# A change to a kernel

A Trainium2 kernel in Tile. Each change is traced through the code before it is run; then its result is given, and at the end why.

## The inputs

From the reference program:

~~~python
D_MODEL = 2048
BATCH = 1
SEQ = 256
DEPTH = 1
PLE_DIM = 256
D_FF = 5632
RET_HEADS = 8
RET_DK = 128
RET_DV = 256
RET_CHUNK = 128
RET_THETA = 10000.0
ATT_HEADS = 16
ATT_KV_HEADS = 4
ATT_DH = 64
WINDOW = 128
ATT_BLOCK = 128
ROPE_THETA = 500000.0
ROPE_DIMS = ATT_DH // 4
LN_EPS = 1e-5
GN_EPS = 1e-5
RET_QK = RET_HEADS * RET_DK
RET_V = RET_HEADS * RET_DV
ATT_Q = ATT_HEADS * ATT_DH
ATT_KV = ATT_KV_HEADS * ATT_DH
IN_SIZES = (RET_QK, RET_QK, RET_V, RET_V, ATT_Q, ATT_KV, ATT_KV, D_MODEL, D_MODEL)
D_IN = sum(IN_SIZES)
SPLIT_POINTS = tuple(int(v) for v in np.cumsum(IN_SIZES)[:-1])
kernel_name = "hybrid_retention_swa_sink_macaron_deepnorm"
_drawn_inputs = setup_inputs
def setup_inputs(seed: int = 0) -> dict:
    key = jax.random.key(seed)
    ks = jax.random.split(key, 20)
    f32 = jnp.float32
    beta = (8.0 * DEPTH) ** -0.25
    def nrm(k, shape, scale):
        return jax.random.normal(k, shape, f32) * scale
    x = jax.random.normal(ks[0], (BATCH, SEQ, D_MODEL), f32)
    p = jax.random.normal(ks[1], (DEPTH, BATCH, SEQ, PLE_DIM), f32)
    offset = jax.random.randint(ks[2], (BATCH, 1), 0, 4096, dtype=jnp.int32)
    positions = offset + jnp.arange(SEQ, dtype=jnp.int32)[None, :]
    ln_g = 1.0 + nrm(ks[3], (DEPTH, 4, D_MODEL), 0.02)
    ln_b = nrm(ks[4], (DEPTH, 4, D_MODEL), 0.02)
    w_ffn1_gu = nrm(ks[5], (DEPTH, D_MODEL, 2 * D_FF), D_MODEL ** -0.5)
    w_ffn1_down = nrm(ks[6], (DEPTH, D_FF, D_MODEL), beta * D_FF ** -0.5)
    w_in = nrm(ks[7], (DEPTH, D_MODEL, D_IN), D_MODEL ** -0.5)
    ret_gn_g = 1.0 + nrm(ks[8], (DEPTH, RET_V), 0.02)
    att_sinks = nrm(ks[9], (DEPTH, ATT_HEADS), 1.0)
    w_ret_out = nrm(ks[10], (DEPTH, RET_V, D_MODEL), RET_V ** -0.5)
    w_att_out = nrm(ks[11], (DEPTH, ATT_Q, D_MODEL), ATT_Q ** -0.5)
    w_mix_out = nrm(ks[12], (DEPTH, D_MODEL, D_MODEL), beta * D_MODEL ** -0.5)
    w_ffn2_gu = nrm(ks[13], (DEPTH, D_MODEL, 2 * D_FF), D_MODEL ** -0.5)
    w_ffn2_down = nrm(ks[14], (DEPTH, D_FF, D_MODEL), beta * D_FF ** -0.5)
    w_ple_gate = nrm(ks[15], (DEPTH, D_MODEL, D_MODEL), D_MODEL ** -0.5)
    w_ple_proj = nrm(ks[16], (DEPTH, PLE_DIM, D_MODEL), beta * PLE_DIM ** -0.5)
    return {"x": x, "p": p, "positions": positions, "ln_g": ln_g, "ln_b": ln_b,
            "w_ffn1_gu": w_ffn1_gu, "w_ffn1_down": w_ffn1_down, "w_in": w_in,
            "ret_gn_g": ret_gn_g, "att_sinks": att_sinks, "w_ret_out": w_ret_out,
            "w_att_out": w_att_out, "w_mix_out": w_mix_out, "w_ffn2_gu": w_ffn2_gu,
            "w_ffn2_down": w_ffn2_down, "w_ple_gate": w_ple_gate, "w_ple_proj": w_ple_proj}
def setup_inputs(seed=0):
    import zlib
    import numpy as np
    out = dict(_drawn_inputs(seed))
    spreads = {}
    factors = {}
    for name, (base, spread) in spreads.items():
        noise = np.random.default_rng([zlib.crc32(name.encode()), seed]).standard_normal(out[name].shape)
        drawn = base * np.exp(spread * noise) if base else spread * noise
        out[name] = __import__('jax').numpy.asarray(drawn.astype(out[name].dtype))
    for name, factor in factors.items():
        out[name] = (out[name] * factor).astype(out[name].dtype)
    return out
~~~

## The kernel

This version passes the check below. Parts that the changes do not touch are left out, as marked.

~~~python
from contextlib import ExitStack
import concourse.bass as bass
import concourse.tile as tile
from concourse import mybir
from concourse._compat import with_exitstack
from concourse.masks import make_identity
F32 = mybir.dt.float32
F32R = mybir.dt.float32r
I32 = mybir.dt.int32
U16 = mybir.dt.uint16
AF = mybir.ActivationFunctionType
ALU = mybir.AluOpType
PSUM = bass.MemoryType.PSUM
P = 128
S = 256
D = 2048
FF = 5632
HR, DK, DV = 8, 128, 256
HA, HKV, DH = 16, 4, 64
# ... lines 20 to 23 left out
KD = D // P
# ... lines 25 to 33 left out
SEVEN = (0, 1, 2, 3)
# ... lines 35 to 49 left out
def layer(ctx: ExitStack, tc: tile.TileContext, io):
# ... lines 51 to 53 left out
    big = ctx.enter_context(tc.tile_pool(name="big", bufs=1))
    slots = ctx.enter_context(tc.tile_pool(name="slots", bufs=SLOTS))
    small = ctx.enter_context(tc.tile_pool(name="small", bufs=3))
    dram = ctx.enter_context(tc.tile_pool(name="dram", bufs=1, space=bass.MemoryType.DRAM))
    psum = ctx.enter_context(tc.tile_pool(name="psum", bufs=8, space=PSUM))
    def bank(name):
        return psum.tile([P, 512], F32, tag="ps", name=name)
    def banks(name):
        return [bank(name + str(j)) for j in range(2)]
    def slot(shape, dt, name):
        return slots.tile(shape, dt, tag="slot", name=name)
# ... lines 65 to 68 left out
        name, at = key[0], key[1:]
# ... lines 70 to 105 left out
        loads, makes, keeps, time = 1, 2, 2, 12
# ... lines 107 to 118 left out
        loads, makes, keeps, time = 1, 1, 2, 0
# ... lines 120 to 129 left out
        loads, makes, keeps, time = 0, 1, 2, 12
# ... lines 131 to 141 left out
        at, time = len(plan), 0
# ... lines 143 to 145 left out
        if ahead and any(isinstance(u, Seven) for u in plan[at - 12 : at + 1]):
# ... lines 147 to 150 left out
    class Turn:
# ... lines 152 to 154 left out
        def part(self, hs=(0, 1)):
            of_src = self.src.bitcast(U16).rearrange("p a (n h) -> p h a n", h=2)
            if hs[0] == 0:
                self.words = slot([P, 2, self.a, self.b * P], U16, "w" + self.name)
            for h in hs:
                act.copy(self.words[:, h], of_src[:, h])
# ... lines 161 to 165 left out
        def join(self, dst, hs=(0, 1)):
            of_dst = dst.bitcast(U16).rearrange("p b (a n h) -> p h a b n", a=self.a, h=2)
            for h in hs:
                act.copy(of_dst[:, h], self.moved[:, h])
        def join_rows(self, dst):
            of_dst = dst.bitcast(U16).rearrange("p a (n h) -> p h a n", h=2)
            for h in range(2):
                act.copy(of_dst[:, h], self.moved[:, h].rearrange("p a b n -> p a (b n)"))
    class Seven:
        loads, makes, keeps, time = 2, 6, 7, 21
# ... lines 176 to 179 left out
        def make(self):
# ... lines 181 to 183 left out
            u, v = (slot([P, 2, 512], F32, w + nm) for w in "uv")
            def shaped(x):
                return x.rearrange("p (g n) -> p g n", g=2) if a.paired else x
            t1, t3, t2, t4 = (shaped(x) for x in (u[:, 0], u[:, 1], v[:, 0], v[:, 1]))
            both = slot([P, 2, 512], F32R, "b" + nm)
            self.b22 = both[:, 0], both[:, 1]
            def part(name):
                hi, lo = (slot([P, 2, 512], F32R, w + name + nm) for w in "hl")
                return hi, lo, [(hi[:, e], lo[:, e]) for e in range(2)]
            a.make_hi()
            self.b11, self.b21 = a.columns(0), a.columns(1)
            act.copy(a.hi, a.raw)
            act.copy(shaped(both[:, 0]), b22)
            dve.tensor_tensor(t3, b12, b22, ALU.add)
            dve.tensor_tensor(t1, b11, b12, ALU.add)
            weave()
            uh, ul, (self.t1, self.t3) = part("u")
            aside()
            act.copy(uh, u)
            dve.tensor_tensor(t2, b11, t3, ALU.add)
            weave()
            dve.tensor_tensor(a.lo, a.raw, a.hi, ALU.subtract)
            weave()
            dve.tensor_tensor(t4, t2, b21, ALU.add)
            weave()
            vh, vl, (self.t2, self.t4) = part("v")
            aside()
            act.copy(vh, v)
            dve.tensor_tensor(shaped(both[:, 1]), b22, shaped(both[:, 0]), ALU.subtract)
            weave()
            dve.tensor_tensor(ul, u, uh, ALU.subtract)
            weave()
            dve.tensor_tensor(vl, v, vh, ALU.subtract)
    woven, beside = [], []
    def weave():
        if woven:
            woven.pop(0)()
    def weave_all():
        while woven:
            woven.pop(0)()
    def aside():
        if beside:
            beside.pop(0)()
    def aside_all():
        while beside:
            beside.pop(0)()
    put_by_sums = {}
    class Prepared:
        loads, makes, keeps, time = 6, 3, 7, 21
        def __init__(self, key, other):
            self.key, self.other = key, other
        def load(self):
# ... lines 236 to 239 left out
            for w, v in zip(("hu", "lu", "hv", "lv"), put_by_sums.pop(self.key)):
                t = slot([P, 2, 512], F32R, w + self.a.name)
                sync.dma_start(t.bitcast(F32), v)
                self.sums.append(t)
        def make(self):
# ... lines 245 to 249 left out
            both = slot([P, 2, 512], F32R, "b" + a.name)
            self.b22 = both[:, 0], both[:, 1]
            split(*(both[:, e].rearrange("p (g n) -> p g n", g=2) for e in range(2)), self.b)
            uh, ul, vh, vl = self.sums
            self.t1, self.t3 = ((uh[:, e], ul[:, e]) for e in range(2))
            self.t2, self.t4 = ((vh[:, e], vl[:, e]) for e in range(2))
    def sums_ahead(items, wait, every):
        def pause():
            for _ in range(every):
                yield
        pairs = [[Chunk(k) for k in items[0]]]
        for _ in range(wait):
            yield
# ... lines 263 to 292 stand in the diff
        while True:
            queued = sum(u.time for u in ready)
            left = room["slots"] - room["used"]
            wanted = must and not ready or not room["quiet"] and queued < room["ahead"]
            if loaded and wanted and loaded[0].makes <= left:
                make_next()
# ... lines 299 to 301 left out
            if plan and queued < room["far"] and plan[0].loads + first.makes <= left:
                u = plan.pop(0)
                u.load()
                room["used"] += u.loads
                loaded.append(u)
                continue
            return
    def make_next():
        u = loaded.pop(0)
        assert u.makes <= room["slots"] - room["used"]
        u.make()
        room["used"] += u.keeps - u.loads
        if u.time:
            ready.append(u)
    def take(key):
        while not ready:
            fill(True)
        u = ready.pop(0)
        assert u.key == key, (u.key, key)
# ... lines 321 to 327 left out
    def slots_for_weights(n, ahead=45, far=90):
        room.update(slots=n, ahead=ahead, far=far)
    def quiet(on):
        room["quiet"] = on
    side = []
    lazy, slow = [], []
    idle = lambda: None
    def run_side(n=1):
        for _ in range(n):
            if side:
                side.pop(0)()
        for jobs in (slow, lazy):
            if jobs and next(jobs[0], "end") == "end":
                jobs.pop(0)
# ... lines 342 to 360 left out
    def tokens_out(key, n_k, lhs, ps, n=512, before=None):
        nk = 1024 // n
        sums = [Sum(ps[t][:, :n], n_k) for t in range(2)]
        for c in range(n_k // nk):
            u = take(key + (c,))
            tokens_chunk(u.chunk, c * nk, lhs, sums, (0, 1), range(nk))
            done(u)
            run_side()
    def block_units(units, keys):
        for kind, p in units:
            if kind == "P":
                plan.extend(Single(keys(n, p)) for n in range(2))
            elif kind == "F":
                plan.append(Single(keys(0, p)))
                fold_at(FOLD_AHEAD[keys(1, p)[0]], keys(1, p))
            else:
                plan.append((Seven if kind == "S" else Prepared)(keys(0, p), keys(1, p)))
    def block(name, units, keys, lhs, forms, sums, fold, before=None):
        sevens = [p for kind, p in units if kind in "SD"]
        extra = []
        for j, (kind, p) in enumerate(units):
            if before is not None:
                before(j)
# ... lines 384 to 440 left out
    def units_of(order, sevens, ahead=()):
        sevens, ahead = list(sevens), list(ahead)
        plain = [p for p in range(KD // 2) if p not in sevens + ahead]
        of = {"S": sevens, "D": ahead, "P": plain, "F": plain}
        return [(kind, of[kind].pop(0)) for kind in order]
# ... lines 446 to 458 left out
    def plan_tokens(key, n_k, nk=2):
        for c in range(n_k // nk):
            plan.append(Single(key + (c,)))
    def paired_out(key, n_k, lhs, ps, before=None):
        sums = [Sum(ps[t], n_k) for t in range(2)]
        for c in range(n_k // 2):
            if before is not None and c % 2 == 0:
                before(c // 2)
            u = take(key + (c,))
            tokens_chunk(u.chunk, 2 * c, lhs, sums, (0, 1))
            done(u)
            run_side()
# ... lines 471 to 551 left out
        at = slice(k0 % 8 * P, (k0 % 8 + nk) * P)
# ... lines 553 to 555 left out
        at = slice(k0 % 8 * P, (k0 % 8 + nk) * P)
# ... lines 557 to 560 left out
    def ln_turn(y, t, i, new, k0, nk, keep=None):
        ps = bank(f"lnps{i}{t}{k0}").rearrange("p (a b) -> p a b", a=4)[:, :nk]
# ... lines 563 to 571 left out
    class Norm:
# ... lines 573 to 596 left out
        def more(self, t, c):
# ... lines 598 to 635 left out
        def run(self, steps, lhs, events, blks=(), calm=2):
            self.vectors = vectors.pop()
            table_of(AF.Sqrt)
            self.new = big.tile([P, KD, 512], F32R, tag="ht", name=f"ht{self.i}")
            per = len(steps) // len(self.cols)
            self.turned, events = [], list(events)
            def of_columns(t, j):
                if (j + 1) % per == 0 and (t or j + 1 < len(steps)):
                    if t:
                        self.behind.append(j // per)
# ... lines 646 to 650 left out
            assert not events
        def put_away(self):
            if self.away is not None:
                for c in range(4):
                    sync.dma_start(self.away[c], self.y[c])
        def first(self, steps, lhs, sums, events):
            kept, events = [], list(events)
            for j, (key, k0, n) in enumerate(steps):
                u = take(key)
                kept.append(u)
# ... lines 661 to 663 left out
            for j, (key, k0, n) in enumerate(steps):
# ... lines 665 to 667 left out
            assert not events and len(set(self.turned)) == 8
            self.put_away()
            table_of(AF.Silu if self.i < 2 else AF.Sigmoid)
# ... lines 671 to 679 left out
    def load_for_norm(i):
        vectors.append(ln_vectors(i))
        if i < 2:
            p_raws.append(slot([P, 2, S], F32, "praw"))
            sync.dma_start(p_raws[0], io["pT"])
    def make_for_norm():
        if p_raws:
            raw, pt = p_raws.pop(), slot([P, 2, 512], F32R, "pt")
            split(pt[:, :, :S], pt[:, :, S:], raw)
            p_parts.append(pt)
    def put_by(blks, between):
        pt = p_parts.pop()
        lhs = lambda k: (pt[:, k, :S], pt[:, k, S:])
        done_blks = []
        for j, blk in enumerate(blks):
            u = take(("w_pp", blk, 0))
            ps = banks(f"pp{blk}")
# ... lines 697 to 702 left out
            done_blks.append((blk, ps))
        for blk, ps in done_blks:
            v = slot([P, 2, 512], F32, f"pps{blk}")
            for t in range(2):
                act.copy(v[:, t], ps[t])
# ... lines 708 to 721 left out
    def load_constants():
        act.dma_start(cst, io["cst"])
        act.dma_start(mask, io["mask"])
        act.dma_start(gn, io["gn"])
        act.dma_start(sink, io["att_sinks"].broadcast_to([P, HA]))
    x_columns = [
        io["x"][0, :, c * 512 : (c + 1) * 512].rearrange("(t p) n -> p t n", t=2) for c in range(4)
    ]
    rows = {i: [dram.tile([P, 2, 512], F32, name=f"y{i}{c}") for c in range(4)] for i in range(2)}
    def rotary_tables():
        n_r, n_a = 64, 8
        w = slot([P, 1024], F32, "rot")
        rows, pos = w[:, 720 : 720 + n_r + n_a], w[:, 800:802]
# ... lines 735 to 743 stand in the diff
        yield
        act.copy(
            rows[:, :n_r].rearrange("p (q n) -> p q n", n=16), ps[:, :P].rearrange("p (q n) -> p q n", n=32)[..., :16]
        )
        act.copy(rows[:, n_r:], ps[:, P : P + n_a])
        dve.tensor_copy(pos, pos_i)
        yield
# ... lines 751 to 753 left out
        dve.tensor_scalar(n, n, MAGIC, None, ALU.subtract)
        dve.tensor_scalar(na, n, 1.0 / 2048.0, MAGIC, ALU.mult, ALU.add)
        dve.tensor_scalar(na, na, MAGIC, 2048.0, ALU.subtract, ALU.mult)
        dve.tensor_tensor(nb, n, na, ALU.subtract)
        yield
        for who, j in ((na, 0), (nb, 0), (na, 1), (nb, 1), (na, 2), (nb, 2), (na, 3)):
            dve.scalar_tensor_tensor(ang, who, -TWO_PI[j], ang, ALU.mult, ALU.add)
            if who is nb and j:
                yield
# ... lines 763 to 767 left out
        yield
        act.activation(nb, n, AF.Sin)
        act.activation(cs, na, AF.Sin)
        yield
# ... lines 772 to 776 left out
        for t in range(2):
            of_r = slice(t * 72, t * 72 + n_r)
            act.copy(
# ... lines 780 to 782 left out
            act.copy(sin_r[:, t], nb[:, of_r][:, None, :].broadcast_to([P, 4, n_r]))
        yield
        of_a = lambda v: v.rearrange("p (t n) -> p t n", t=2)[:, :, n_r:]
        for two in range(2):
            act.copy(cos_a[:, :, two * n_a : two * n_a + n_a], of_a(cs))
        act.copy(sin_a, of_a(nb))
        trig.extend((cos_r, table[:, 256:768].rearrange("p (q n) -> p q n", n=16), cos_a, sin_a))
        yield
    def gu_units(name, j):
        if j == 0:
            return [("P", p) for p in range(KD // 2)]
        if name == "f2" and j in AHEAD:
            plain = "P" if j < 4 else "F"
            if j % 2 and j > 1:
                return units_of(f"{plain}SDSSDSP", SEVEN, AHEAD[j])
            return units_of(*((f"P{plain}SDSDSP", SEVEN[:3]) if j % 2 else (f"P{plain}SSDSSP", SEVEN)), AHEAD[j])
        if j in FIVE[name]:
            return units_of("FSSFSSSP", SEVEN + (SEVEN_MORE,))
        order = "FFSSFSSP" if name == "f1" or j > 8 else "PFSSFSSP"
        return units_of(order, SEVEN[: order.count("S")])
    def gu_keys(name, j):
        return lambda n, p: (name + "_gu", j, n, p)
    def down_units(n_held):
# ... lines 806 to 808 left out
        for out, order in ((first, FIRST_DOWN), (second, SECOND_DOWN)):
            n = order.count("S")
            of = {"S": sevens[:n], "P": sorted(plain + sevens[n:], key=lambda p: (p in sevens, p))}
            of["F"] = of["P"]
            out += [(kind, of[kind].pop(0)) for kind in order]
            assert not of["S"] and not of["P"]
        return first, second[:-n_held], [p for _, p in second[-n_held:]]
    def down_keys(name, b):
        return lambda n, p: (name + "_down", 2 * b + n, p)
    def plan_ffn(name):
        for j in range(KF // 4):
            block_units(gu_units(name, j), gu_keys(name, j))
        first, second, held = down_units(HELD_PAIRS[name == "f2"])
        block_units(first, down_keys(name, 0))
        block_units(second, down_keys(name, 1))
        plan.extend(Single(down_keys(name, 1)(n, p)) for n in range(2) for p in held)
    def ffn(name, i, ht, norm, keep, residual, keepers, away):
        if i == 0:
            slots_for_weights(9)
        rhs = lambda k: (ht[:, k, :S], ht[:, k, S:])
        raws = {}
        made = {}
        def forms(p):
            return made[p // 2](p % 2)
# ... lines 833 to 870 left out
        for j in range(KF // 4):
# ... lines 872 to 880 left out
            got = []
# ... lines 882 to 891 left out
            def before(u, j=j, offset=KD // 2 - len(units)):
                u += offset
                if j == 0 and norm is None and u % 2 == 0:
                    first_chunk(u // 2)
                    if u == 6:
                        slots_for_weights(30)
                    if u == 2:
                        load_constants()
                if j == 0 and u == 7:
                    for g in sorted({p // 2 for p in SEVEN}):
                        hi, lo = (slot([P, 8, P], F32R, f"{name}f{w}{g}") for w in "hl")
                        made[g] = seven_forms(keep[g], hi, lo)
                    if FIVE["f1"] and name == "f1":
                        both = slot([P, 2, 4, P], F32R, "f1fm")
                        made[SEVEN_MORE // 2] = seven_forms(keep[SEVEN_MORE // 2][:, :2], both[:, 0], both[:, 1])
                    if name == "f2":
                        g = AHEAD[1][0] // 2
                        made[g] = forms_of([ht[:, 4 * g : 4 * g + 4, :]], f"{name}f{g}")
                if name == "f2" and j and u == 0:
                    slots_for_weights(AHEAD_SLOTS - j)
                if j == KF // 4 - 1 and u in (4, 6):
                    convert(u // 2 - 2)
            block(f"{name}{j}", units, gu_keys(name, j), rhs, forms, sums, lambda *a: got.extend(seven_common(*a)), before)
            if got:
                weave_all()
                gated(j, *got, pg, pu)
                continue
            v = slot([P, 2, 512], F32, f"{name}v{j}")
            for t in range(2):
                act.activation(v[:, t], pg[t], AF.Silu)
# ... lines 922 to 926 left out
        def others(n, ahead=45):
            slots_for_weights(SLOTS - 4 - n - (2 if lazy else 0), ahead, max(90, ahead + 12))
# ... lines 929 to 931 left out
        made = {}
        first, second, held = down_units(HELD_PAIRS[name == "f2"])
        n_of = {}
        for b, units in enumerate((first, second + [("P", p) for p in held])):
            s = sum(kind == "S" for kind, p in units)
            n_of[b] = {(t, n): KF - (2 * s if t and n else s) for t in range(2) for n in range(2)}
        def fold(b):
            def f(*a):
                e, w, z = seven_common(*a)
                def scaled(x, v):
                    dve.scalar_tensor_tensor(x, x, 2.0 * ALPHA, v, ALU.mult, ALU.add)
                woven.extend((
                    lambda: scaled(y[2 * b][:, 0], e[:, 0]),
                    lambda: scaled(y[2 * b][:, 1], w[:, 1]),
                    lambda: scaled(y[2 * b + 1], z),
                ))
            return f
        when = {}
        for at, (kind, p) in enumerate(first):
            if p // 2 > 1:
                when.setdefault(p // 2, max(0, at - LEAD))
        def before_unit(u):
            new = [g for g in when if when[g] == u]
            others(2 * KF // 4 - (KF // 4 - len(acts) - len(new)) + (2 if u >= 10 else 0))
            lows = [convert_high(g) for g in new]
# ... lines 957 to 959 left out
            if u % 2 == 0 and 2 <= u < 2 + 2 * len(SEVEN_DOWN):
                at = u // 2 - 1
                made[SEVEN_DOWN[at]] = seven_forms(
# ... lines 963 to 968 left out
        pn = [banks(f"{name}d{n}") for n in range(2)]
# ... lines 970 to 978 left out
        last = {}
        for at, (kind, p) in enumerate(second + [("P", p) for p in held]):
            last[p // 2] = at
        def before_unit(u):
            others(2 * sum(at >= u for at in last.values()) + (4 if u < 12 else 9), 45 if u < len(second) - 5 else last_ahead)
# ... lines 984 to 990 left out
        pt_ = [banks(f"{name}e{t}") for t in range(2)]
# ... lines 992 to 994 left out
        slots_for_weights(27, last_ahead, last_ahead + 24)
# ... lines 996 to 998 left out
        norm = Norm((2, 3), sums, combine, y, stats, i, 4 * LN_EPS, keepers, away, (0, 3))
        if i < 2:
            events = ((8, (0, 0)), (10, (0, 1)), (11, (0, 2)), (12, "make"), (12, "make"), (12, "sums"))
            norm.run(steps, lhs, events, (0, 1), 4)
        else:
            norm.run(steps, lhs, ((9, (0, 0)), (11, (0, 1))))
# ... lines 1005 to 1011 stand in the diff
    mix_keys = lambda n, p: ("w_mix", n, p)
# ... lines 1013 to 1028 stand in the diff
            plan_tokens(("w_att2", j), KD // 2)
        for b in range(2):
            block_units(RET_UNITS[b], ret_keys(b))
        block_units(MIX_UNITS, mix_keys)
        for blk in range(2, 4):
            plan_tokens(("w_mix", blk), KD)
    def later(n, job):
        for j in range(n):
            if len(side) <= j:
                side.append(idle)
        side.insert(n, job)
    def mixers(ht, norm, residual, keepers, away):
        rhs = lambda k: (ht[:, k, :S], ht[:, k, S:])
        rq, rk, aq = [], [], []
        made = {}
        forms = lambda p: made[p // 2](p % 2)
        sums_of, keep = {}, {}
        def forms_step(g, step):
            if step == 0:
                sums_of[g] = forms_sums(whole([ht[:, 4 * g : 4 * g + 4, :]], f"gaf{g}w"))
            else:
                hi, lo = (slot([P, 8, P], F32R, f"gaf{g}{w}") for w in "hl")
                made[g] = forms_split(sums_of.pop(g), hi, lo)
        def mixer_block(name, units, keys, lhs, before=None):
            ps = [banks(name + w) for w in "ab"]
            got = []
            block(
                name, units, keys, lhs, forms, block_sums(ps, units, KD), lambda *a: got.extend(seven_common(*a)), before
            )
            weave_all()
            e, w, z = got
            dve.tensor_tensor(e[:, 0], e[:, 0], ps[0][0], ALU.add)
            dve.tensor_tensor(e[:, 1], w[:, 1], ps[1][0], ALU.add)
            for t in range(2):
                dve.tensor_tensor(z[:, t], z[:, t], ps[t][1], ALU.add)
            return [e, z]
        def rotated(v, name, to, of_heads):
# ... lines 1066 to 1077 left out
            def cross():
# ... lines 1079 to 1083 left out
                for to_half, of in enumerate((b, a)):
# ... lines 1085 to 1088 left out
            def add():
                w = kept.pop("w")
                dve.tensor_tensor(x[..., a], x[..., a], w[:, 0], ALU.subtract)
                dve.tensor_tensor(x[..., b], x[..., b], w[:, 1], ALU.add)
                kept["t"] = Turn(v, name)
            def join():
                kept.pop("t").join(to())
            return [cross, scale, add, lambda: kept["t"].part(), lambda: kept["t"].move(), idle, join]
        def both_rotated(got, name, to, of_heads):
            def new():
                to.append(slot([P, 4, S], F32, f"{name}t{len(to)}"))
                return to[-1]
            a, b = (rotated(v, f"{name}{n}", new, of_heads) for n, v in enumerate(got))
            return a[:4] + [b[0], a[4], b[1], b[2], b[3], b[4], a[6], idle, idle, b[6]]
        rv = []
        def values(blk, ps):
            hi, lo = (slot([P, 2, 512], F32R, f"rv{w}{blk}") for w in "hl")
            for t in range(2):
                split(hi[:, t], lo[:, t], ps[t])
            rv.append((hi, lo))
        pv = [banks(f"rv{n}") for n in range(2)]
        sums = [[Sum(pv[n][t], KD) for n in range(2)] for t in range(2)]
        norm.by_transfer = 3,
        norm.first(
            [(("w_rv", n, p), 2 * p, n) for p in range(FRONT_PAIRS) for n in range(2)], rhs, sums, (
                (5, (1, 0)), (6, (1, 1)), (7, (1, 2)), (7, "more"), (8, (0, 3)), (8, (1, 3)), (9, ("move", 3)), (10, "go"),
            )
# ... lines 1116 to 1133 stand in the diff
                    forms_step(0, n)
                u = take(("w_rv", n, p))
                tokens_chunk(u.chunk, 2 * p, rhs, [sums[t][n] for t in range(2)], (0, 1))
                done(u)
                run_side()
        for blk in range(2):
# ... lines 1140 to 1172 stand in the diff
                q, k = rq[h // 4][:, h % 4, :], rk[h // 4][:, h % 4, :]
                ps = bank(f"rs{h}").rearrange("p (a b) -> p a b", a=2)
                pe.matmul(ps[:, 0, :S], k[:, :P], q, start=True, stop=True)
                pe.matmul(ps[:, 1, :P], k[:, P:], q[:, P:], start=True, stop=True)
                s = slot([P, 384], F32, f"rsc{h}")
                d = decay[h // 2][:, h % 2, :]
                dve.tensor_tensor(s[:, :S], ps[:, 0, :S], d[:, :S], ALU.mult)
                dve.tensor_tensor(s[:, S:], ps[:, 1, :P], d[:, S:], ALU.mult)
                keep["w", h] = s
            return f
        def ret1b(h):
            def f():
                s, parts = keep.pop(("w", h)), slot([P, 2, 384], F32R, f"rsp{h}")
                split(parts[:, 0], parts[:, 1], s)
                keep["s", h] = parts
            return f
        def ret2(h):
            def f():
                s = keep.pop(("s", h))
                v = [x[:, :, h % 2 * DV : h % 2 * DV + DV] for x in rv[h // 2]]
                ps = bank(f"ro{h}").rearrange("p (a b) -> p a b", a=2)
                for t, blks in ((0, ((0, 0),)), (1, ((P, 0), (S, 1)))):
                    for col, tk in blks:
                        at = slice(col, col + P)
                        for a, b in ((1, 0), (0, 0), (0, 1)):
                            pe.matmul(
                                ps[:, t, :DV], s[:, a, at], v[b][:, tk],
                                start=(a, tk) == (1, 0) and col != S, stop=b == 1 and (t, col) in ((0, 0), (1, S)),
                            )
                st = small.tile([P, 2, 6], F32, tag="gst", name=f"gst{h}")
                if h % 2 == 0:
                    keep["v", h // 2] = small.tile([P, 4, 2], F32, tag="gmv", name=f"gmv{h}")
                mv = keep["v", h // 2]
                for t in range(2):
                    dve.bn_stats(st[:, t], ps[:, t, :DV])
                    dve.bn_aggr(mv[:, h % 2 * 2 + t], st[:, t])
                keep["m", h] = ps
            return f
        def ret2b(c):
            def f():
                mv = keep.pop(("v", c))
                rs = small.tile([P, 4], F32, tag="grs", name=f"grs{c}")
                rsqrt(rs, mv[:, :, 1], 4, GN_EPS)
                o = keep["o", c] = slot([P, 2, 512], F32, f"ron{c}")
                for e in range(2):
                    ps = keep.pop(("m", 2 * c + e))
                    for t in range(2):
                        j = 2 * e + t
                        dve.tensor_scalar(
                            o[:, t, e * DV : e * DV + DV], ps[:, t, :DV], mv[:, j, 0:1], rs[:, j : j + 1],
                            ALU.subtract, ALU.mult,
                        )
            return f
        def ret2c(c):
            def f():
                o = keep.pop(("o", c))
                dve.tensor_tensor(o, o, gate_v[c], ALU.mult)
                keep["t", c] = Turn(o, f"ro{c}")
            return f
        def ret3(c):
            return lambda: keep["t", c].part()
        def ret3a(c):
            return lambda: keep["t", c].move()
        def ret3b(c):
            def f():
                raw = slot([P, 4, S], F32, f"ron{c}t")
                keep.pop(("t", c)).join(raw)
                for j in range(4):
                    if j % 2 == 0:
                        ret_t.append(slot([P, 2, 512], F32R, f"rett{len(ret_t)}"))
                    gk = gn[:, 4 * c + j : 4 * c + j + 1]
                    hi, lo = ret_t[-1][:, j % 2, :S], ret_t[-1][:, j % 2, S:]
# ... lines 1245 to 1273 stand in the diff
                c = m // 4
                q, k = aq[c][:, m % 4, :], akv[:, c, :]
                ps = banks(f"as{m}")
                for e in range(2):
                    r = slice(e * DH, (e + 1) * DH)
                    pe.matmul(ps[e][:, :P], q[r, :P], k[r, :P], start=True, stop=True)
                    pe.matmul(ps[e][:, P:384], q[r, P:], k[r, :], start=True, stop=True)
# ... lines 1281 to 1292 left out
                dve.tensor_tensor(es, skb, mx, ALU.subtract)
                keep["a", m] = s, nm, es
            return f
        def att1b(m):
            def f():
                s, nm, es = keep["a", m]
                act.activation(es, es, AF.Exp)
                sm = small.tile([P, 2, 2], F32, tag="asm", name=f"asm{m}")
                for t in range(2):
                    for e in range(2):
                        x = s[:, e, :P] if t == 0 else s[:, e, P:]
                        act.activation(
                            x, x, AF.Exp, bias=nm[:, t, e : e + 1], accum_out=sm[:, t, e : e + 1]
                        )
                keep["b", m] = sm
            return f
        def att1c(m):
            def f():
                (s, nm, es), sm = keep.pop(("a", m)), keep.pop(("b", m))
                dve.tensor_tensor(sm, sm, es, ALU.add)
                dve.reciprocal(sm, sm)
                for t in range(2):
                    for e in range(2):
                        x = s[:, e, :P] if t == 0 else s[:, e, P:]
                        dve.tensor_scalar(x, x, sm[:, t, e : e + 1], None, ALU.mult)
                keep["p", m] = s
            return f
        def att2(m):
            def f():
                keep["t", m] = Turn(keep.pop(("p", m)), f"at{m}")
                keep["t", m].part()
            return f
        def att2a(m):
            return lambda: keep["t", m].move()
        def att2b(m):
            def f():
                keep["pt", m] = slot([P, 2, 384], F32, f"apt{m}")
                keep.pop(("t", m)).join_rows(keep["pt", m])
            return f
        def att3(m):
            def f():
                pt = keep.pop(("pt", m))
                c = m // 4
                ps = banks(f"ao{m}")
                for e in range(2):
                    r = slice(e * DH, (e + 1) * DH)
                    g = 2 * c + e
                    v = akv[:, 2:4, g * DH : (g + 1) * DH]
                    pe.matmul(ps[e][r, :S], v[:, 0], pt[:, e, :S], start=True, stop=False)
                    pe.matmul(ps[e][r, P:S], v[:, 1], pt[:, e, S:], start=False, stop=True)
                if m % 2 == 0:
                    att_t.append(slot([P, 2, 512], F32R, f"attt{m}"))
                d = att_t[-1][:, m % 2, :]
                for e in range(2):
                    r = slice(e * DH, (e + 1) * DH)
# ... lines 1348 to 1380 stand in the diff
        mix_t = []
        y = {}
        def of_pairs(v, k):
            a = v[k // 2][:, k % 2, :]
            return a[:, :S], a[:, S:]
        def split_turned(turn):
            raw = slot([P, 4, S], F32, f"mixr{len(mix_t)}")
            turn.join(raw)
            for j in (0, 2):
                mt = slot([P, 2, 512], F32R, f"mixt{len(mix_t)}")
                mix_t.append(mt)
                split(mt[:, :, :S], mt[:, :, S:], raw[:, j : j + 2])
        slots_for_weights(20)
        for j in range(4):
            v = sig[4 + j]
            act.activation(v, v, AF.Sigmoid)
            pa = banks(f"ma{j}")
            paired_out(("w_att2", 2 * j), KD // 2, lambda k: of_pairs(att_t, k), pa)
            for t in range(2):
                dve.tensor_tensor(v[:, t], v[:, t], pa[t], ALU.mult)
            if j in (0, 0 + 1):
                g = j - 0
                made[g] = forms_of(ret_t[2 * g : 2 * g + 2], f"mrf{g}")
        for b in range(2):
            for v in sig[2 * b : 2 * b + 2]:
                act.activation(v, v, AF.Sigmoid)
            pr = mixer_block(f"mr{b}", RET_UNITS[b], ret_keys(b), lambda k: of_pairs(ret_t, k))
            for n in range(2):
                j = 2 * b + n
                dve.tensor_tensor(sig[j], sig[j], pr[n], ALU.mult)
                dve.tensor_tensor(sig[j], sig[j], sig[4 + j], ALU.add)
            t0, t1 = (Turn(v, f"mx{2 * b + n}") for n, v in enumerate(sig[2 * b : 2 * b + 2]))
            side.extend((
                t0.part, lambda t0=t0, t1=t1: (t0.move(), t1.part()), t1.move,
                lambda t0=t0: split_turned(t0), lambda t1=t1: split_turned(t1),
# ... lines 1416 to 1420 left out
        slots_for_weights(16)
        lazy.append(sums_ahead(ahead[10:], 3, 2))
# ... lines 1423 to 1429 left out
        pm = [banks(f"mo{blk}") for blk in range(2)]
        block("mo0", MIX_UNITS, mix_keys, lhs, None, [[Sum(pm[n][t], KD) for n in range(2)] for t in range(2)], None, before_mix)
        for blk in range(2):
            residual_added(blk, pm[blk])
        load_for_norm(1)
        ps = banks("mo2")
        y[2] = load_columns(residual, 2, "mixy")
        tokens_out(("w_mix", 2), KD, lhs, ps)
        residual_added(2, ps)
        y[3] = load_columns(residual, 3, "mixy")
        ps = banks("mo3")
# ... lines 1441 to 1443 left out
        slots_for_weights(26, 136, 160)
# ... lines 1445 to 1450 left out
        norm = Norm((3,), sums, combine, y, stats, 1, LN_EPS, keepers, away, (0, 2))
        norm.run(steps, lhs, ((8, (0, 0)), (10, (0, 1)), (10, "sums")), (2, 3))
        return norm
    def embedding(ht, norm, y):
        stats = small.tile([P, 2, 4, 6], F32, tag="stats", name="plst", bufs=1)
        def finish(blk, ps, sg, t, pieces=1):
# ... lines 1457 to 1464 left out
        def first_half(mv, rstd):
            for c in range(4):
                ln_normal(y, 0, mv, rstd, g, b, 4 * c, 4)
                sync.dma_start(io["out"][0, :P, c * 512 : c * 512 + 512], y[c][:, 0])
# ... lines 1469 to 1487 left out
        def last_half():
# ... lines 1489 to 1510 left out
            last, at = y[3][:, 1], slice(512, 1024)
# ... lines 1512 to 1550 left out
        for blk in range(2):
# ... lines 1552 to 1560 left out
        for blk in range(2, 4):
# ... lines 1562 to 1588 left out
    def load_x_chunk(c):
# ... lines 1590 to 1595 left out
        parts = [slice(0, 1), slice(1, 2), slice(2, 4)]
        for at in parts:
# ... lines 1598 to 1609 left out
        for at in second.parts:
# ... lines 1611 to 1616 left out
        ps = bank("warm")
        for _ in range(WARM):
# ... lines 1619 to 1630 left out
        for blk in range(2, 4):
# ... lines 1632 to 1639 left out
def kernel(**inputs):
# ... lines 1641 to 1657 left out
    rq, rk, rv, rg, aq, ak, av, gr, ga = np.split(
# ... lines 1659 to 1662 left out
    order = lane // 32 * 16 + lane % 16 + 64 * half_of
    rq, rk = (w.reshape(D, HR, DK)[:, :, order].reshape(D, HR * DK) for w in (rq, rk))
    heads = np.array([[8 * c + i, 8 * c + 4 + i] for c in range(2) for i in range(4)]).ravel()
    aq = aq.reshape(D, HA, DH)[:, heads].reshape(D, HA * DH)
# ... lines 1667 to 1682 left out
    decay = np.concatenate([full(s_), full(s_ + 128)[:, :, 128:]], axis=2) * DK**-0.5
    decay = put(decay.transpose(1, 0, 2).astype(f32))
# ... lines 1685 to 1715 left out
    io = {
        k[3:]: nc.dram_tensor(k, v.shape, mybir.dt.from_np(v.dtype), kind="ExternalInput").ap()
        for k, v in arrays.items()
    }
    io["out"] = nc.dram_tensor("out_h", (1, S, D), F32, kind="ExternalOutput").ap()
# ... lines 1721 to 1724 left out
~~~

## The check

Each version is built for the chip and then run in the instruction-level simulator with its race detector on. The run must end, and the outputs must be finite and agree with the reference within bounds. A version can fail by a data race, a semaphore race, a deadlock, NaN or inf, wrong values, a read of memory that it has not written, or a refusal by the build. The simulator fills memory that was never written with NaN and refuses most reads of bytes that still belong to an earlier tile. Tile gives a tile its slot at its first write; tiles of one tag take their slots in the order in which the code first writes them, while other ready work may be reordered; a deadlock over slots is found when the kernel is built. The race detector takes semaphore waits and drains, with what follows from them, as order. Queue order serves between TensorE's matmuls and transposes, except in the row-tile case below; on another engine it does not order a compute instruction's write after an earlier compute instruction's read, whatever the distance. It also counts as data races, when nothing orders them, two engines on one PSUM bank and 32-partition quadrant, reads included; two matmuls from different row tiles of one tiling mode into one bank and quadrant; and two Pool instructions in which different Q7 cores both read or both write the same 16 partitions, the cores being counted from each operand's start partition. A wait on an engine's compute instruction covers its earlier compute instructions. Most reads of SBUF or PSUM bytes last written under another tensor's name are refused, padding included.

## Change 1, to the kernel above

~~~diff
--- before.py
+++ after.py
@@ -263,30 +263,34 @@
         for j, (key, _) in enumerate(items):
             a, b = pairs.pop()
             b11, b21, b12, b22 = a.of(a.raw, 0), a.of(a.raw, 1), b.of(b.raw, 0), b.of(b.raw, 1)
-            u, v = (slot([P, 2, 512], F32, w + a.name) for w in "uv")
-            t1, t3, t2, t4 = (x.rearrange("p (g n) -> p g n", g=2) for x in (u[:, 0], u[:, 1], v[:, 0], v[:, 1]))
-            parts = [slot([P, 2, 512], F32R, w + a.name) for w in ("hu", "lu", "hv", "lv")]
-            uh, ul, vh, vl = parts
+            new = lambda w, dt=F32R: slot([P, 2, 512], dt, w + a.name)
+            halves = lambda x: (x[:, e].rearrange("p (g n) -> p g n", g=2) for e in range(2))
             away = [dram.tile([P, 2, 512], F32, name=f"{w}{a.name}") for w in ("hud", "lud", "hvd", "lvd")]
             put_by_sums[key] = away
+            u = new("u", F32)
+            t1, t3 = halves(u)
             dve.tensor_tensor(t1, b11, b12, ALU.add)
             dve.tensor_tensor(t3, b12, b22, ALU.add)
             yield from pause()
+            uh, v = new("hu"), new("v", F32)
+            t2, t4 = halves(v)
             act.copy(uh, u)
             dve.tensor_tensor(t2, b11, t3, ALU.add)
             dve.tensor_tensor(t4, t2, b21, ALU.add)
             yield from pause()
+            vh, ul = new("hv"), new("lu")
             act.copy(vh, v)
+            dve.tensor_tensor(ul, u, uh, ALU.subtract)
+            yield from pause()
+            vl = new("lv")
+            dve.tensor_tensor(vl, v, vh, ALU.subtract)
+            for at, part in zip(away[:2], (uh, ul)):
+                sync.dma_start(at, part.bitcast(F32))
             if j + 1 < len(items):
                 pairs.append([Chunk(k) for k in items[j + 1]])
-            dve.tensor_tensor(ul, u, uh, ALU.subtract)
             yield from pause()
-            dve.tensor_tensor(vl, v, vh, ALU.subtract)
-            for e in range(2):
-                sync.dma_start(away[e], parts[e].bitcast(F32))
-            yield from pause()
-            for e in range(2, 4):
-                sync.dma_start(away[e], parts[e].bitcast(F32))
+            for at, part in zip(away[2:], (vh, vl)):
+                sync.dma_start(at, part.bitcast(F32))
     loaded, ready = [], []
     room = {"slots": 0, "used": 0, "ahead": 45, "far": 90, "quiet": False, "woven": 0}
     def fill(must=False):
@@ -735,9 +739,13 @@
         ang, n, na, nb, cs = (w[:, 144 * j : 144 * j + 144] for j in range(5))
         pos_i = slot([P, 2], I32, "pos_i")
         act.dma_start(pos_i, io["positions"].rearrange("b (t p) -> p (b t)", p=P))
+        for _ in range(3):
+            yield
         spread = slot([P, 2, P], F32, "inv")
         for j in range(2):
             act.copy(spread[:, j], cst[:, j : j + 1].broadcast_to([P, P]))
+        yield
+        yield
         ps = bank("inv")
         for j in range(2):
             pe.transpose(ps[:, j * P : j * P + P], spread[:, j], ident)
@@ -1005,7 +1013,7 @@
         return norm
     GATE_UNITS = units_of("PPSSPSSP", (0, 1, 2, 3))
     RET_UNITS = [units_of(order, SEVEN[: order.count("S")]) for order in ("SPSPSPSP", "PSPSPPPP")]
-    QK_UNITS = [units_of(order, SEVEN[: order.count("S")]) for order in ("PPPSPSPP", "PPPSPPSP", "PPPSPPSP")]
+    QK_UNITS = [units_of(order, SEVEN[: order.count("S")]) for order in ("PPPSPSPP", "PPSPSPPP", "PPSPSPPP")]
     qk_keys = lambda b: lambda n, p: ("w_in_f2", (0, 4, 16)[b] + 2 * n, p)
     gate_keys = lambda b: lambda n, p: ("w_in_f2", 29 + 4 * b + 2 * n, p)
     MIX_UNITS = [("P", p) for p in range(KD // 2)]
@@ -1013,16 +1021,15 @@
     ret_keys = lambda b: lambda n, p: ("w_ret2", 4 * b + 2 * n, p)
     def plan_mixers():
         block_units([("P", p) for p in range(KD // 2)], lambda n, p: ("w_rv", n, p))
-        for b in range(2):
+        for b in range(3):
             block_units(QK_UNITS[b], qk_keys(b))
-            plan_tokens(("w_rv", 2 + b), KD)
-        block_units(QK_UNITS[2], qk_keys(2))
         plan_tokens(("w_in_f", 20), KD, nk=4)
-        for grp in range(8, 16, 2):
-            plan_tokens(("w_in_f2", grp), KD)
+        for blk in range(2, 4):
+            plan_tokens(("w_rv", blk), KD)
         plan_tokens(("w_av",), KD, nk=4)
-        for grp in range(21, 29, 2):
-            plan_tokens(("w_in_f2", grp), KD)
+        for j in range(4):
+            plan_tokens(("w_in_f2", 8 + 2 * j), KD)
+            plan_tokens(("w_in_f2", 21 + 2 * j), KD)
         for b in range(2):
             block_units(GATE_UNITS, gate_keys(b))
         for j in range(0, 8, 2):
@@ -1116,18 +1123,7 @@
         )
         later(1, lambda: norm.join(3))
         slots_for_weights(24)
-        def angles():
-            yield from rotary_tables()
-            for who, jobs in (
-                ("aq", lambda v: both_rotated(v, "aq", aq, "a")),
-                ("ak", lambda v: rotated(v, "ak", lambda: akv[:, 0:2, :], "a")),
-            ):
-                while who not in keep:
-                    yield
-                for f in jobs(keep.pop(who)):
-                    yield
-                    f()
-        slow.append(angles())
+        slow.append(rotary_tables())
         for p in range(FRONT_PAIRS, KD // 2):
             for n in range(2):
                 if p == 5:
@@ -1140,33 +1136,30 @@
             values(blk, pv[blk])
         slots_for_weights(14)
         ahead = [(gu_keys("f2", j)(0, p), gu_keys("f2", j)(1, p)) for j in AHEAD for p in AHEAD[j]]
-        lazy.append(sums_ahead(ahead[:2], 3, 4))
-        lazy.append(sums_ahead(ahead[2:6], 2, 3))
-        lazy.append(sums_ahead(ahead[6:10], 2, 2))
-        for b in range(2):
-            got = mixer_block("r" + "qk"[b], QK_UNITS[b], qk_keys(b), rhs)
+        lazy.append(sums_ahead(ahead[:3], 3, 3))
+        lazy.append(sums_ahead(ahead[3:6], 1, 2))
+        for b in range(3):
+            name = ("rq", "rk", "aq")[b]
+            got = mixer_block(name, QK_UNITS[b], qk_keys(b), rhs)
             assert not side
-            side.extend(both_rotated(got, "r" + "qk"[b], (rq, rk)[b], "r"))
-            ps = banks(f"rv{2 + b}")
-            tokens_out(("w_rv", 2 + b), KD, rhs, ps)
-            values(2 + b, ps)
-        decay = []
-        def load_decay(u):
-            if u == 5:
-                for j in range(4):
-                    decay.append(slot([P, 2, 384], F32, f"dec{j}"))
-                    act.dma_start(decay[j], io["decay"][:, 2 * j : 2 * j + 2, :])
-        keep["aq"] = mixer_block("aq", QK_UNITS[2], qk_keys(2), rhs, load_decay)
-        made.clear()
+            side.extend(both_rotated(got, name, (rq, rk, aq)[b], name[0]))
+        slots_for_weights(16)
         akv = slot([P, 4, S], F32, "akv")
         ps = banks("ak")
         tokens_out(("w_in_f", 20), KD, rhs, ps, n=256)
         ak = slot([P, 2, 256], F32, "ak")
         for t in range(2):
             act.copy(ak[:, t], ps[t][:, :S])
-        keep["ak"] = ak
-        grp = 8
-        assert not side
+        side.extend(rotated(ak, "ak", lambda: akv[:, 0:2, :], "a"))
+        for blk in range(2, 4):
+            ps = banks(f"rv{blk}")
+            tokens_out(("w_rv", blk), KD, rhs, ps)
+            values(blk, ps)
+        decay = {}
+        def load_decay(j):
+            decay[j] = slot([P, 2, 384], F32, f"dec{j}")
+            act.dma_start(decay[j], io["decay"][:, 2 * j : 2 * j + 2, :])
+        load_decay(0)
         ret_t, gate_v = [], []
         def ret1(h):
             def f():
@@ -1245,29 +1238,6 @@
                     act.mul(hi, raw[:, j], gk)
                     dve.scalar_tensor_tensor(lo, raw[:, j], gk, hi, ALU.mult, ALU.subtract)
             return f
-        both = lambda a, b: lambda: (a(), b())
-        def two_heads(h, last=idle):
-            side.append(ret1(h))
-            side.append(both(ret1b(h), ret1(h + 1)))
-            side.append(both(ret1b(h + 1), ret2(h)))
-            side.append(ret2(h + 1))
-            side.append(both(ret2b(h // 2), last))
-        two_heads(0)
-        for h in range(0, HR, 2):
-            ps = banks(f"rg{h}")
-            paired_out(("w_in_f2", grp), KD, rhs, ps)
-            grp += 2
-            g = slot([P, 2, 512], F32, f"rgs{h}")
-            for t in range(2):
-                act.activation(g[:, t], ps[t], AF.Silu)
-            gate_v.append(g)
-            c = h // 2
-            side.extend((ret2c(c), ret3(c), ret3a(c)))
-            if h + 2 < HR:
-                two_heads(h + 2, ret3b(c))
-            else:
-                side.extend((idle, ret3b(c)))
-        assert len(aq) == 2 and not slow
         att_t = []
         def att1(m):
             def f():
@@ -1348,33 +1318,49 @@
                     act.copy(d[r, :S], ps[e][r, :S])
                     dve.tensor_tensor(d[r, S:], ps[e][r, :S], d[r, :S], ALU.subtract)
             return f
-        begin = [0, 4, 8, 12, 17, 21, 25, 29]
-        at = [[] for _ in range(40)]
-        for j, job in enumerate(side):
-            at[j].append(job)
-        side.clear()
+        more = sums_ahead(ahead[6:10], 0, 1)
+        at = [[] for _ in range(72)]
         for m in range(8):
-            for j, part in ((0, att1), (2, att1b), (3, att1c), (4, att2), (5, att2a), (7, att2b)):
-                at[begin[m] + j].append(part(m))
-            at[begin[m] + 10].append(att3(m))
-        side.extend((lambda jobs=jobs: [f() for f in jobs]) for jobs in at)
+            for j, part in zip((0, 2, 4, 5, 6, 8, 11), (att1, att1b, att1c, att2, att2a, att2b, att3)):
+                at[1 + 8 * m + j].append(part(m))
+        for c in range(4):
+            h = 2 * c
+            for j, part in (
+                (0, ret1(h)), (2, ret1b(h)), (2, ret1(h + 1)), (4, ret1b(h + 1)), (4, ret2(h)), (7, ret2(h + 1)),
+                (8, ret2b(c)), (12, ret2c(c)), (14, ret3(c)), (15, ret3a(c)), (19, ret3b(c)),
+            ):
+                at[4 + 16 * c + j].append(part)
+            for j in (6, 10, 11, 15):
+                at[4 + 16 * c + j].append(lambda: next(more, None))
+            if c < 3:
+                at[4 + 16 * c + 9].append(lambda c=c: load_decay(c + 1))
+        at[67].append(lambda: next(more, None))
+        for step in range(2):
+            at[4 + 3 * 16 + 10 + step].append(lambda step=step: forms_step(1, step))
+        def spread_out():
+            for jobs in at:
+                for f in jobs:
+                    f()
+                yield
+        slots_for_weights(12)
+        slow.append(spread_out())
         ps = banks("av")
         tokens_out(("w_av",), KD, rhs, ps, n=256)
         for t in range(2):
             dve.tensor_copy(akv[:, 2 + t, :], ps[t][:, :S])
-        slots_for_weights(18)
         sig = []
         for j in range(4):
-            def before(c, j=j):
-                if j < 2:
-                    return
-                if c < 2:
-                    forms_step(j - 2, c)
+            ps = banks(f"rg{j}")
+            paired_out(("w_in_f2", 8 + 2 * j), KD, rhs, ps)
+            g = slot([P, 2, 512], F32, f"rgs{j}")
+            for t in range(2):
+                act.activation(g[:, t], ps[t], AF.Silu)
+            gate_v.append(g)
             ps = banks(f"gt{j}")
-            paired_out(("w_in_f2", 21 + 2 * j), KD, rhs, ps, before)
+            paired_out(("w_in_f2", 21 + 2 * j), KD, rhs, ps)
             sig.append(slot([P, 2, 512], F32, f"sig{j}"))
             for t in range(2):
-                (act.copy if j < 2 else dve.tensor_copy)(sig[-1][:, t], ps[t])
+                act.copy(sig[-1][:, t], ps[t])
         slots_for_weights(22)
         for b in range(2):
             sig += mixer_block(f"ga{b}", GATE_UNITS, gate_keys(b), rhs)
~~~

### Trace

1. Hunks in order.
 - `sums_ahead`: `u, uh, v, vh, ul, vl` take slots just before first use; four stores go to `away`.
 - `rotary_tables`: five more `yield`s, three before `spread` and two before bank `inv`.
 - `QK_UNITS[1:]` become "PPSPSPPP".
 - `plan_mixers`: new unit order.
 - `mixers` front: `slow` holds only `rotary_tables()`.
 - Middle: three mixer blocks run in a row; `made.clear()` goes; `decay` becomes a dict loaded piecewise.
 - The retention loop and `both`/`two_heads` go.
 - A 72-step table `at`, driven by `spread_out` on `slow`, carries retention, attention, `more` and `forms_step(1, ..)`. `rg` and `gt` alternate; `sig` is copied by `act`.

2. `sums_ahead` data flow. `t1, t3 = halves(u)` unpacks two views of u; `t2, t4` come from v. The order is t1 and t3, `uh` from u, t2 from t3, t4 from t2, `vh` from v, `ul = u - uh`, `vl = v - vh`. Every read follows its write in code. `zip(away[:2], (uh, ul))` and `zip(away[2:], (vh, vl))` match names hud, lud, hvd, lvd, the order in which `Prepared.load` zips "hu", "lu", "hv", "lv". The lambda `new` reads the current `a`, and each iteration remakes it before use. No wrong pairing here.

3. Do all sums get written before `Prepared` reads them? An item has four pauses. `sums_ahead(ahead[:3], 3, 3)` needs 3 + 36 yields plus one ending call, 40. `sums_ahead(ahead[3:6], 1, 2)` needs 1 + 24 + 1 = 26. Together 66. `more` with wait 0, every 1 and four items needs 16 + 1 = 17 calls. The table gives 4 per c over four c, 16, and `at[67]` one more. So `more` ends exactly. `ahead[10:]` keeps its `lazy` entry. The slices 0:3, 3:6, 6:10 and 10: cover the list.

4. Plan order against `take`. The plan is w_rv, QK 0 to 2, ("w_in_f", 20), rv 2 and 3, av, then 8+2j and 21+2j alternating, then gates. The takes are the front, rq/rk/aq, `ak`, rv2, rv3, `av`, `rg{j}`, `gt{j}`, `ga`. They agree, so `assert u.key == key` holds.

5. `assert not side` after each block. `both_rotated` returns 4 + 10 = 14 jobs, which now must drain within one mixer block instead of also during an rv output. rk has six P units, two Singles each, and two S units: 14 units taken. The block's `run_side` lines are left out; one per take gives exactly 14. The lazy total supports that count: 3·14 + 4 + 16 + 4 = 66, as step 3 needs. No printed line contradicts it.

6. Is `trig` full before the rq rotation? `p == 5` sits in the loop from `FRONT_PAIRS`, so at least p = 5, 6, 7 run: 6 calls. The rq block adds 14 on step 5's reading. The printed yields before `trig.extend` number 3 + 2 + 1 + 1 + 1 + 2 + 1 + 1 + 1 = 13, so it falls on call 14 of 20, with room for a few in unprinted lines. It is in time on what is printed.

7. `ak` rotation against attention. After aq, `side` holds 14 jobs; `ak` output pops 4; 7 more are appended; rv2 and rv3 pop 16. One job is left, `join` into `akv[:, 0:2]`. The first av call pops it before `slow` advances, and step 0 of `at` is empty. `att1(0)` at step 1 runs on the second av call. Its keys are written. `akv[:, 2:4]` is written after four av calls, at the end of step 3; `att3(0)` is step 12. Both halves precede their readers.

8. The clock of `spread_out`. av takes 4 calls (steps 0–3). Each `rg` or `gt` takes 8. So `rg{c}` covers 4+16c to 11+16c and `gt{c}` covers 12+16c to 19+16c. `ret2c(c)` at 16+16c reads `gate_v[c]`, appended after step 11+16c. Middle trip c = 2: appended after 43, read at 48. Last: after 59, read at 64. The greatest indices are `att3(7)` at 68 and `ret3b(3)` at 71, inside 72 entries. Steps 68 to 71 fall on the first four takes of `ga0`, its "PP". `ret_t` and `att_t` are complete well before `ma0`.

9. `decay`. `load_decay(0)` precedes the table. `load_decay(c + 1)` is at 13+16c; `ret1(2c+2)` reads at 20+16c. `decay[h // 2]` is therefore present for heads 0 to 7, and each tile is written by its DMA under its own name.

10. Do the shared keys collide? `ret2c` writes `keep["t", c]` and `att2` writes `keep["t", m]`: the same tuple for c = m. Attention holds it in steps 6+8m to 9+8m, retention in 16+16c to 23+16c. For 0: 6–9 against 16–23; 1: 14–17 against 32–39; 2: 22–25 against 48–55; 3: 30–33 against 64–71. The intervals never meet, and `pop` clears each. The other keys use distinct letters.

11. `made`. `QK_UNITS` have two S units, pairs 0 and 1, thus `made[0]`. It is no longer cleared, and its source `ht` is unchanged, so GATE may use it. GATE also needs pairs 2 and 3, `made[1]`. `forms_step(1, 0)` and `(1, 1)` are at 62 and 63, before `ga0` starts after 67.

12. PSUM. During gates: two for the output, up to two `ro` held until `ret2b`, plus a transient `rs`, `as` pair or `ao` pair: at most 6 of 8 at a code point. In `ga0`, `att3(7)` adds two to the block's four before the first S. `inv` spans one call. Tile serializes two engines on a bank. `act.copy(sig..)` reads PSUM, which the Trainium skill's PSUM page allows ScalarE.

13. Slots: does code order ever hold more than SLOTS? Its value is left out. Step 51: rv 2, rq, rk, aq, `akv` and decay 5, `made[0]` 2, sig 2, ret_t 4, att_t 3, retention 2, attention 2, `more` at most 7 = 29, with 12 for weights 41. `ga1`, at an unchanged setting of 22: sig 6, ret_t 8, att_t 4, `made` 4 and three results make about 47, and that existed before. The rv3 stretch with 16 for weights: rv 8, rotated 6, `made` 2, rotation about 3, sums up to 7, decay 1 gives about 43. The middle of that stretch may run a few higher, so the margin is close but not shown to be exceeded.

14. Small tiles: `gmv`, `gst`, `grs` and `asm` have 3 buffers; attention starts are 8 steps apart and retention pairs 16, so no more than two of a tag are live. Removed names `both`, `grp` and `begin` have no printed user left.

15. Weighing. No race, wrong index or unwritten read follows from the printed lines. The riskiest new access is `ret2c(c)` reading `gate_v[c]`, closed by 16+16c against the append after 11+16c; the shared "t" key is closed by step 10. The remaining risk is a slot deadlock at build in the rv2/rv3 stretch, where the limit is unseen. The forecast is a pass.

Verdict before the run: it passes the check (chance of passing: 73 in 100).

### Result

The version passed the check. It also gave the right result on a Trainium2 chip.

## Why change 1 passed

A near version deadlocked:

~~~text
DeadlockException: Deadlock detected!
Tile ao70_10644 (needed by I-10646, InstMatmult from kernel.py::1319) is waiting for a slot of tag 'ps' of pool 'psum' (bufs=8); all of that tag's slots are held by ga0a0_10289, ga0a1_10290, ga0b0_10291, ga0b1_10292, ga0s0_10468, ga0s1_10469, ga0s2_10470, ga0s3_10471.
If the tiles on a line above must be live at the same time, raise bufs= for their tag or give some of them another tag.
  line 1715, in kernel: with tile.TileContext(nc) as tc:
~~~

From that version to this one:

~~~diff
--- before.py
+++ after.py
@@ -1024,7 +1024,7 @@
         for b in range(3):
             block_units(QK_UNITS[b], qk_keys(b))
+        plan_tokens(("w_in_f", 20), KD, nk=4)
         for blk in range(2, 4):
             plan_tokens(("w_rv", blk), KD)
-        plan_tokens(("w_in_f", 20), KD, nk=4)
         plan_tokens(("w_av",), KD, nk=4)
         for j in range(4):
@@ -1124,12 +1124,5 @@
         later(1, lambda: norm.join(3))
         slots_for_weights(24)
-        def angles():
-            yield from rotary_tables()
-            while "ak" not in keep:
-                yield
-            for f in rotated(keep.pop("ak"), "ak", lambda: akv[:, 0:2, :], "a"):
-                yield
-                f()
-        slow.append(angles())
+        slow.append(rotary_tables())
         for p in range(FRONT_PAIRS, KD // 2):
             for n in range(2):
@@ -1152,9 +1145,4 @@
             side.extend(both_rotated(got, name, (rq, rk, aq)[b], name[0]))
         slots_for_weights(16)
-        for blk in range(2, 4):
-            ps = banks(f"rv{blk}")
-            tokens_out(("w_rv", blk), KD, rhs, ps)
-            values(blk, ps)
-        assert not side
         akv = slot([P, 4, S], F32, "akv")
         ps = banks("ak")
@@ -1163,5 +1151,9 @@
         for t in range(2):
             act.copy(ak[:, t], ps[t][:, :S])
-        keep["ak"] = ak
+        side.extend(rotated(ak, "ak", lambda: akv[:, 0:2, :], "a"))
+        for blk in range(2, 4):
+            ps = banks(f"rv{blk}")
+            tokens_out(("w_rv", blk), KD, rhs, ps)
+            values(blk, ps)
         decay = {}
         def load_decay(j):
~~~

The tight place is PSUM at the start of `ga0`. Tag "ps" has `bufs=8`. `ps = [banks(name + w) for w in "ab"]` keeps four banks for the whole block, and the message shows four more, `ga0s0` to `ga0s3`, for its S units. From the first S no bank is left, and all eight are released only after the block's later matmuls. `att3(7)` opens `banks(f"ao{m}")`, so it must come before that S or after banks are free again.

`run_side` advances only the first entry of `slow`. With `slow.append(rotary_tables())` that entry has ended, so `spread_out()` starts on the first av take. Step 68 lands on `ga0`'s first take; "PPSSPSSP" puts four P takes before the first S. This counts one `run_side` per take and takes the four `ga0s` banks as opened at the first S; both lie in left-out block lines.

In the near version `angles()` sat ahead in `slow`, waiting for `keep["ak"] = ak`, then used eight calls: one yield out of the wait and seven jobs. Every table step moved eight takes later, so `att3(7)` fell on `ga0`'s ninth take, its third S. The message names `ao70` waiting behind exactly those eight tiles. Here `side.extend(rotated(ak, ...` puts the rotation on `side` instead: six of its seven jobs run during rv3 and the `join` on the first av take, so it uses no call of `slow`. The rule: all eight slots of the tag are held, as the message says, and here they are released only after the block's later matmuls, which stand behind the matmul that needs `ao70`.

The trace in hindsight. The forecast was right. Step 8 decided it ("Steps 68 to 71 fall on the first four takes of `ga0`, its "PP""), with step 12 ("before the first S"). Step 12 did not count the four banks that an S adds, so it did not say why the order matters; step 15 named other accesses as riskiest. Recounted, the 66 and 17 calls, the 13 yields, the table indices and the 29 slots hold. Steps 5, 6 and 8 rest on one `run_side` per unit taken, in left-out lines; step 13 rests on the unprinted SLOTS and on estimates. The pass settles step 13's doubt about a slot deadlock and step 5's drained `side`.

To carry over. When side work is driven by a queue that advances only its first generator, count how many calls an earlier entry still uses, and check that no job needing PSUM banks runs while a block holds all eight.
